# A change to a kernel

A Trainium2 kernel in raw Bass. Each change is traced through the code before it is run; then its result is given, and at the end why.

## The inputs

From the reference program:

~~~python
D_MODEL = 1024
BATCH = 1
SEQ = 256
DEPTH = 2
CHUNK = 64
RET_HEADS = 4
RET_DK = 128
RET_DV = 256
CA_HEADS = 8
CA_DH = 64
CA_LEFT_CHUNKS = 8
REL_CLIP = 256
DA_HEADS = 4
DA_DH = 64
Q_BLOCK = 128
FFN_HIDDEN = -(-8 * D_MODEL // (3 * 256)) * 256
ROPE_THETA = 10000.0
LN_EPS = 1e-5
NEG_INF = -1e30
DEEPNORM_ALPHA = (2.0 * DEPTH) ** 0.25
DEEPNORM_BETA = (8.0 * DEPTH) ** -0.25
N_BRANCHES = 3
RET_QK_W = RET_HEADS * RET_DK
RET_V_W = RET_HEADS * RET_DV
CA_W = CA_HEADS * CA_DH
DA_QK_W = 2 * DA_HEADS * DA_DH
DA_V_W = DA_HEADS * 2 * DA_DH
IN_WIDTHS = (RET_QK_W, RET_QK_W, RET_V_W, RET_V_W, CA_W, CA_W, CA_W, DA_QK_W, DA_QK_W, DA_V_W, N_BRANCHES * D_MODEL)
IN_IS_VALUE = (False, False, True, False, False, False, True, False, False, True, False)
IN_TOTAL = sum(IN_WIDTHS)
PLE_DIM = 256
D_FF = 2752
M_HEADS = 4
M_HEAD_DIM = 256
M_WIDTH = M_HEADS * M_HEAD_DIM
M_CHUNK = 64
CONV_K = 4
A_Q_HEADS = 16
A_KV_HEADS = 4
A_HEAD_DIM = 64
WINDOW = 128
EPS = 1e-6
def setup_inputs(seed=0):
    out = dict(first_inputs(seed))
    for name, value in second_inputs(seed + 1).items():
        if name != "x":
            out[name + "_2"] = value
    return out
def setup_inputs(seed=0):
    import zlib
    import numpy as np
    out = dict(_drawn_inputs(seed))
    spreads = {}
    factors = {'ret_norm_g': 8.0,
     'ca_rel_bias': 8.0,
     'da_lambda_q1': 8.0,
     'da_lambda_k1': 2.721,
     'da_lambda_q2': 7.694,
     'da_lambda_k2': 7.15,
     'da_norm_g': 8.0,
     'w_branch_b': 4.731,
     'b_merge': 8.0,
     'ffn1_norm_2': 3.943,
     'mix_norm_2': 3.29,
     'm_conv_b_2': 54.379,
     'm_igate_b_2': 200.0,
     'm_out_norm_2': 5.442,
     'a_q_norm_2': 8.0,
     'a_k_norm_2': 8.0,
     'a_sinks_2': 27.095,
     'ffn2_norm_2': 4.027,
     'ple_norm_2': 36.626}
    for name, (base, spread) in spreads.items():
        noise = np.random.default_rng([zlib.crc32(name.encode()), seed]).standard_normal(out[name].shape)
        drawn = base * np.exp(spread * noise) if base else spread * noise
        out[name] = __import__('jax').numpy.asarray(drawn.astype(out[name].dtype))
    for name, factor in factors.items():
        out[name] = (out[name] * factor).astype(out[name].dtype)
    return out
~~~

## The kernel

This version passes the check below. Parts that the changes do not touch are left out, as marked.

~~~python
import math
from contextlib import ExitStack
import concourse.bass as bass
import numpy as np
from concourse import mybir
F32 = mybir.dt.float32
F32R = mybir.dt.float32r
I32 = mybir.dt.int32
ALU = mybir.AluOpType
ACT = mybir.ActivationFunctionType
AXX = mybir.AxisListType.X
P = 128
S = 256
R = S // P
D = 1024
KT = D // P
# ... lines 17 to 25 stand in the diff
DH, DDH = 4, 64
# ... lines 27 to 32 left out
MH, MDH = 4, 256
CONV_K = 4
AH, AKV, ADH = 16, 4, 64
# ... lines 36 to 47 stand in the diff
        self.dst = dst
        self.first = first
        self.form = form
        self.g = g
        self.gate = gate
        self.h = h
        self.half = half
        self.heads = heads
        self.i = i
        self.j = j
        self.kept = kept
        self.kg = kg
        self.kind = kind
        self.kt0 = kt0
        self.last = last
        self.last_chunks = last_chunks
        self.lhs = lhs
        self.m = m
        self.made = made
        self.n = n
        self.new = new
        self.nk = nk
        self.nth = nth
        self.o = o
# ... lines 72 to 78 stand in the diff
        self.s = s
        self.scale = scale
        self.slot = slot
        self.src = src
        self.t = t
        self.table = table
        self.tile = tile
        self.u = u
        self.which = which
        self.width = width
class Plan:
    def __init__(self):
        self.steps = []
        self.units = []
        self.t = self.s = self.o = self.rows = self.roped = self.probs = self.n_gate = 0
        self.d = [0, 0]
        self.cc = {}
# ... lines 96 to 101 stand in the diff
    def next_t(self):
        self.t += 1
        return self.t - 1
    def next_s(self):
        self.s += 1
        return self.s - 1
    def next_o(self):
        self.o += 1
        return self.o - 1
    def unit(self, w, lhs, kt0, nk, n, pair, nth, first, last, after_t, form="rows"):
        u = len(self.units)
        self.units.append((w, kt0, nk, n))
        self.add("unit", u=u, lhs=lhs, kt0=kt0, nk=nk, n=n, pair=pair, nth=nth, first=first, last=last,
                 after_t=after_t, form=form)
        return u
# ... lines 117 to 128 stand in the diff
    def split_rows(src, dst, nkt, scale=1.0, rows=0, after_o=0):
        for r in range(R):
            for kg in range(0, nkt, 4):
                last = p.next_t()
                p.add("split", t=last, src=src, dst=dst, tile=r, kg=kg, scale=scale, rows=rows, after_o=after_o)
        return last
# ... lines 135 to 137 left out
    t_x = split_rows("x", "x", KT)
    p.add("lambda")
    q = {}
    for i, (name, c0, buf, off) in enumerate([
# ... lines 142 to 144 left out
        if name in ("rq", "rk"):
            q[name + "_rope"] = p.add("rope", of=q[name], src=buf, heads=RH, half=RDK // 2, table="ret", n=p.count("roped"))
# ... lines 147 to 162 stand in the diff
        if i >= 1:
# ... lines 164 to 175 stand in the diff
            p.add("ca_s", h=i, s=p.next_s(), after_t=t_c)
# ... lines 177 to 186 left out
    t_b = split_rows("cq", "ob", 4, after_o=o + 1)
    for src in ("dq", "dk"):
# ... lines 189 to 191 left out
    for i in range(DH + 2):
# ... lines 193 to 196 left out
        if 1 <= i <= DH:
            tt[i - 1] = p.next_t()
            p.add("probs_T", h=i - 1, t=tt[i - 1], of="da", n=i, slot=(2 * (i - 1)) % 4)
        if i >= 2:
# ... lines 201 to 214 stand in the diff
        p.add("resid", c=c, n=j, old=ALPHA, new=1.0)
    p.add("norm", which=0, rows=p.count("rows"))
# ... lines 217 to 220 left out
def plan_ffn(p, w_gate, w_up, w_down, width, up_at, t_x, old=1.0, new=0.5):
    nch = -(-width // 256)
    turned = None
    for c in range(nch + 1):
        if c < nch:
# ... lines 226 to 232 left out
            made = ch
        if c >= 1:
            pw = min(256, width - 256 * (c - 1))
            turned = p.next_t()
            p.add("split_act", t=turned, i=c - 1, width=pw, made=before)
        before = made
# ... lines 239 to 246 stand in the diff
    for j in range(2):
        p.add("resid", c=Step(u=ends[j], pair=j, nth=nth[j]), n=j, old=old, new=new)
def plan_block2():
    p = Plan()
    def split_rows(src, dst, nkt, scale=1.0, rows=0, after_o=0):
        for r in range(R):
            for kg in range(0, nkt, 4):
                last = p.next_t()
                p.add("split", t=last, src=src, dst=dst, tile=r, kg=kg, scale=scale, rows=rows, after_o=after_o)
        return last
# ... lines 257 to 259 left out
    def ffn(name, which):
        plan_ffn(p, name + "_w_gate", name + "_w_up", name + "_w_down", F2, None, rms(which))
# ... lines 262 to 329 stand in the diff
        p.add("resid", c=c, n=j, old=1.0, new=1.0)
    ffn("ffn2", 2)
# ... lines 332 to 341 stand in the diff
        self.nc, self.base, self.end = nc, base, end
    def at(self, name, offset, shape, dt=F32):
# ... lines 344 to 346 left out
        return self.nc.alloc_sbuf_tensor_at(name, list(shape), dt, offset=self.base + offset), offset + size
def build(nc, plan1, plan2, a):
    plans = [plan1, plan2]
    with ExitStack() as ctx:
        def sem(name):
            return ctx.enter_context(nc.semaphore(name))
        psum = [ctx.enter_context(nc.psum_tensor(f"bank{i}", [P, 512], F32)) for i in range(8)]
        DB, TB, SB, OB = psum[0:4], psum[4:6], psum[6], psum[7]
        w_loaded = [sem(f"w_loaded{i}") for i in range(NRAW)]
# ... lines 356 to 360 left out
        d_done = [sem(f"d_done{i}") for i in range(4)]
# ... lines 362 to 364 left out
        s_ready = sem("s_ready")
# ... lines 366 to 368 left out
        rows = sem("rows")
        roped = sem("roped")
        tanh_done = sem("tanh_done")
        maxed = sem("maxed")
        soft = sem("soft")
        mixed = sem("mixed")
        gates = sem("gates")
        silu = sem("silu")
# ... lines 377 to 387 stand in the diff
        squared = sem("squared")
        summed = sem("summed")
# ... lines 390 to 396 stand in the diff
        p_bias = sem("p_bias")
# ... lines 398 to 419 left out
        def buf(name, shape, dt=F32, at=None):
            nonlocal o
            if at is None:
                b[name], o = mem.at(name, o, shape, dt)
            else:
                b[name], end = mem.at(name, at, shape, dt)
                return end
        q0 = o
# ... lines 428 to 431 left out
        c0 = o
# ... lines 433 to 435 left out
        for n in ("dq", "dk", "dv"):
            buf(n, [P, R, 512])
# ... lines 438 to 443 stand in the diff
        buf("oc_l", [P, 4, S], F32R, at=end)
        end = buf("act_h", [P, 22, S], F32R, at=q0)
# ... lines 446 to 461 left out
        end = buf("ffn_s", [P, 2, R, 256], at=g0)
        buf("ffn_a", [P, 2, R, 256], at=end)
# ... lines 464 to 477 stand in the diff
        buf("aqT", [P, 8, S])
# ... lines 479 to 481 left out
        end = buf("ib", [P, R, MH, P], at=m_o0)
        buf("lfb", [P, R, MH, P], at=end)
        buf("Pn2", [P, 4, 384])
# ... lines 485 to 490 stand in the diff
        buf("gain", [P, 2, D])
# ... lines 492 to 506 left out
        rc, c1, v, y, tn = scr[:, 64:80], scr[:, 80:84], scr[:, 84:124], scr[:, 124:164], scr[:, 164:204]
# ... lines 508 to 531 left out
        for block_no, plan in enumerate(plans):
# ... lines 533 to 538 left out
            with nc.Fori(0, DEPTH) as layer:
                with nc.Block() as block:
# ... lines 541 to 553 left out
                        def link(ins):
                            chain[0] += 1
                            ins.then_inc(pool_chain, 1)
                            pool.wait_ge(pool_chain, chain[0])
# ... lines 558 to 614 left out
                    def _(act):
                        chain = [0]
                        def link(ins):
                            chain[0] += 1
                            ins.then_inc(act_chain, 1)
                            act.wait_ge(act_chain, chain[0])
# ... lines 621 to 643 left out
                        for st in steps:
# ... lines 645 to 688 left out
                            elif k in ("ca_s", "da_s"):
                                n = st.h if k == "ca_s" else st.g
                                act.wait_ge(maxed, n + 1 + (CH if k == "da_s" else 0))
# ... lines 692 to 696 left out
                                last.then_inc(soft, 1)
                            elif k == "probs_T":
                                act.wait_ge(t_ready[st.t % 2], st.t // 2 + 1)
# ... lines 700 to 706 stand in the diff
                                act.activation(lamv[:, 2:4], lamv[:, 0:2], ACT.Exp).then_inc(lam_exp, 1)
# ... lines 708 to 714 stand in the diff
                                    for bank in range(4):
                                        act.wait_ge(d_done[bank], st.last_chunks[bank // 2] + 1)
# ... lines 717 to 719 left out
                                if st.which < 3:
                                    act.wait_ge(rows, st.rows)
# ... lines 722 to 728 left out
                            elif k == "m_log":
                                act.wait_ge(logs, 1)
                                act.activation(lnf, absf, ACT.Exp, scale=-1.0).then_inc(logs, 1)
# ... lines 732 to 738 stand in the diff
                                act.wait_ge(unit_done, st.c.u + 1)
                                for r in range(R):
                                    bank = DB[2 * st.c.pair + r]
                                    link(act.activation(b["aqk"][:, r, 1024:1280], bank[:, 0:256], ACT.Copy))
                                    act.activation(b["av"][:, r, :], bank[:, 256:512], ACT.Copy)\
# ... lines 744 to 757 stand in the diff
                                last.then_inc(soft, 1)
# ... lines 759 to 761 left out
                            elif k == "m_pv":
                                act.wait_ge(o_ready, st.o + 1)
                                act.wait_ge(rec_done, st.h + 1)
                                for r in range(R):
                                    scale = rec2[:, 4 * r + st.h:4 * r + st.h + 1]
                                    link(act.activation(b["junk2"][:, :], OB[:, r * MDH:(r + 1) * MDH], ACT.Square, scale=scale,
                                                        accum_out=ss2[:, 2 * st.h + r:2 * st.h + r + 1]))
                                for r in range(R):
                                    scale = rec2[:, 4 * r + st.h:4 * r + st.h + 1]
# ... lines 771 to 773 left out
                            elif k == "m_fin":
                                act.wait_ge(rows, st.rows)
                                act.dma_start(b["gain"][:, 0, :], row("gain_ffn2")).then_inc(p_gain[0], 16)
                            elif k == "a_turn":
                                act.wait_ge(t_ready[st.t % 2], st.t // 2 + 1)
                                dst = b["akT"][:, :, :] if st.half == 2 else b["aqT"][:, 4 * st.half:4 * st.half + 4, :]
                                act.activation(dst[:, :, st.tile * P:st.tile * P + P],
# ... lines 781 to 787 stand in the diff
                                    last = act.activation(part, part, ACT.Exp, bias=nmx2[:, at:at + 1],
# ... lines 789 to 791 left out
                                last.then_inc(soft, 1)
# ... lines 793 to 798 left out
                    def _(dve):
                        chain = [0]
                        def link(ins):
                            chain[0] += 1
                            ins.then_inc(dve_chain, 1)
                            dve.wait_ge(dve_chain, chain[0])
# ... lines 805 to 823 left out
                        for st in steps:
# ... lines 825 to 856 left out
                                    dve.scalar_tensor_tensor(dst, b["gt"][:, st.j, r, :], 1.0, DB[bank][:, :], ALU.add,
                                                             ALU.mult).then_inc(d_done[bank], 1)
# ... lines 859 to 915 left out
                            elif k == "da_fin":
# ... lines 917 to 924 left out
                                last.then_inc(rows, 1)
                            elif k == "gate":
                                dve.wait_ge(unit_done, st.c.u + 1)
                                dve.wait_ge(p_gate, 16)
# ... lines 929 to 942 stand in the diff
                                    if st.b:
                                        dve.wait_ge(d_done[bank], st.c.nth + 1)
                                        last = dve.tensor_tensor(m, m, g, ALU.add)
                                        if st.rows and r == R - 1:
                                            last.then_inc(rows, 1)
                            elif k == "resid":
                                dve.wait_ge(unit_done, st.c.u + 1)
                                for r in range(R):
# ... lines 951 to 956 left out
                                    ins.then_inc(d_done[bank], 1)
                            elif k == "norm":
                                for bank in range(4):
                                    dve.wait_ge(d_done[bank], st.last_chunks[bank // 2] + 1)
                                dve.wait_ge(p_norm, 16 * (st.which + 1))
# ... lines 962 to 967 left out
                                for r in range(R):
# ... lines 969 to 972 left out
# ... lines 973 to 982 stand in the diff
                                slot, count = {0: (0, 1), 1: (1, 1), 2: (0, 3), 3: (1, 2)}[st.which]
                                dve.wait_ge(p_gain[slot], 16 * count)
# ... lines 985 to 987 left out
                                last.then_inc(rows, 1)
# ... lines 989 to 992 left out
                            elif k == "m_log":
                                dve.wait_ge(unit_done, st.c.u + 1)
                                dve.wait_ge(p_vec, 16)
                                for r in range(R):
                                    bank = 2 * st.c.pair + r
                                    dve.tensor_tensor(ifv[:, 8 * r:8 * r + 8], DB[bank][:, 0:8], b["vec2"][:, 144:152], ALU.add)\
                                       .then_inc(d_done[bank], 1)
# ... lines 1000 to 1008 left out
                            elif k == "conv":
                                dve.wait_ge(unit_done, st.c.u + 1)
                                dve.wait_ge(p_conv, 16)
                                for ct in range(2):
# ... lines 1013 to 1016 left out
                                    for back in (1, 2, 3):
                                        ins = dve.scalar_tensor_tensor(t[:, back:S], DB[bank][:, 0:S - back],
                                                                       w[:, 3 - back:4 - back], t[:, back:S], ALU.mult, ALU.add)
# ... lines 1020 to 1029 stand in the diff
                                last = dve.scalar_tensor_tensor(t, b["gt"][:, st.i % 2, :, 0:256], 1.0, t, ALU.add, ALU.mult)
                                last.then_inc(conv_out, 1)
                            elif k == "a_norm":
                                for r in range(R):
                                    dve.wait_ge(squared, r + 1)
                                    dve.tensor_reduce(ssq[:, 20 * r:20 * r + 20], b["sq"][:, :].rearrange(
                                        "p (h k) -> p h k", h=AH + AKV), AXX, ALU.add).then_inc(summed, 1)
# ... lines 1037 to 1039 left out
                            elif k == "m_gate":
# ... lines 1041 to 1047 stand in the diff
                                dve.wait_ge(s_ready, st.s + 1)
                                dve.wait_ge(p_bias, 16)
# ... lines 1050 to 1055 left out
                                                         0.0, ALU.add, ALU.max, mx2[:, h:h + 1]).then_inc(s_done, 1)
# ... lines 1057 to 1067 stand in the diff
                                    ins = dve.tensor_tensor_reduce(b["Pn"][:, h, part], SB[:, part], b["Pn"][:, h, part],
# ... lines 1069 to 1077 left out
                            elif k == "m_fin":
# ... lines 1079 to 1086 left out
                                last.then_inc(rows, 1)
# ... lines 1088 to 1093 stand in the diff
                                dve.tensor_tensor_reduce(b["Pn"][:, n % 4, 256:384], SB[:, 256:384], b["masks"][:, 1, 128:256],
# ... lines 1095 to 1103 left out
                                ins.then_inc(maxed, 1)
                            elif k == "aa_out":
# ... lines 1106 to 1112 stand in the diff
                                for r in range(R):
                                    dst = b["aqk"][:, r, ADH * g:ADH * g + 256].rearrange("p (h n) -> p h n", h=4)
# ... lines 1115 to 1117 left out
                            elif k in ("merge2", "ple"):
                                dve.wait_ge(unit_done, st.c.u + 1)
                                for r in range(R):
# ... lines 1121 to 1142 stand in the diff
                                    dve.wait_ge(silu, 2 * st.m + r + 1)
                                    if st.width < 256:
                                        dve.memset(b["ffn_a"][:, st.i % 2, r, st.width:256], 0.0)
                                    dve.tensor_tensor(b["ffn_a"][:, st.i % 2, r, 0:st.width], b["ffn_s"][:, st.i % 2, r, 0:st.width],
                                                      DB[bank][:, st.width:2 * st.width], ALU.mult).then_inc(d_done[bank], 1)
                    @block.tensor
                    def _(pe):
# ... lines 1150 to 1153 left out
                        for st in steps:
                            k = st.kind
                            if k == "unit":
                                if st.first and st.nth:
                                    for r in range(R):
                                        pe.wait_ge(d_done[2 * st.pair + r], st.nth)
# ... lines 1160 to 1164 left out
                                lh, ll = split_of[st.lhs]
                                s = st.u % NS
# ... lines 1167 to 1178 stand in the diff
                                    out = DB[2 * st.pair + r][:, 0:st.n]
                                    for i in range(st.nk):
                                        kt = st.kt0 + i
                                        h, lo = lh[:, kt, r * P:r * P + P], ll[:, kt, r * P:r * P + P]
                                        w_h, w_l = wh[:, s, i * st.n:(i + 1) * st.n], wl[:, s, i * st.n:(i + 1) * st.n]
# ... lines 1184 to 1187 left out
                            elif k in ("split", "split_act", "turn", "a_turn", "probs_T"):
# ... lines 1189 to 1191 left out
                                if k == "split":
                                    if st.rows:
                                        pe.wait_ge(rows, st.rows)
# ... lines 1195 to 1206 left out
                                        src = [b["aqk"][:, st.tile, (4 * st.half + i) * P:(4 * st.half + i + 1) * P] for i in range(4)]
# ... lines 1208 to 1355 left out
    rope = np.zeros((S, 2, 96), f)
    for d, at in ((RDK, 0), (DDH, RDK // 2)):
# ... lines 1358 to 1373 left out
    at = 0
# ... lines 1375 to 1392 left out
    last_chunks = [0, 0]
    o = 0
    for st in p.steps:
        if st.kind in ("split", "split_act"):
# ... lines 1397 to 1411 left out
        if st.kind in ("norm", "rms"):
# ... lines 1413 to 1415 left out
        if st.kind in ("ret_fin", "da_fin", "m_fin"):
# ... lines 1417 to 1453 left out
~~~

## The check

Each version is built for the chip and then run in the instruction-level simulator with its race detector on. The run must end, and the outputs must be finite and agree with the reference within bounds. A version can fail by a data race, a semaphore race, a deadlock, NaN or inf, wrong values, a read of memory that it has not written, or a refusal by the build. The simulator fills memory that was never written with NaN and refuses most reads of bytes that still belong to an earlier tile.

## Change 1, to the kernel above

~~~diff
--- before.py
+++ after.py
@@ -17,9 +17,9 @@
 DEPTH = 2
 CHUNK = 64
 NEG = -1e30
-UNIT = 2048
-NRAW = 3
-NS = 2
+UNIT = 1024
+NRAW = 6
+NS = 4
 RH, RDK, RDV = 4, 128, 256
 CH, CDH = 8, 64
 GH = 8
@@ -36,12 +36,13 @@
 WINDOW = 128
 PLE = 256
 class Step:
-    def __init__(self, after_t=None, b=None, c=None, dst=None, first=None, form=None, g=None,
-                 gate=None, h=None, half=None, heads=None, i=None, j=None, kept=None, kg=None,
-                 kind=None, kt0=None, last=None, last_chunks=None, lhs=None, m=None, made=None,
-                 n=None, new=None, nk=None, nth=None, o=None, of=None, off=None, old=None,
-                 after_o=None, pair=None, roped=None, rows=None, s=None, scale=None, slot=None,
+    def __init__(self, after_o=None, after_t=None, b=None, c=None, dst=None, first=None, form=None,
+                 g=None, gate=None, h=None, half=None, heads=None, i=None, j=None, kept=None,
+                 kg=None, kind=None, kt0=None, last=None, last_chunks=None, lhs=None, m=None,
+                 made=None, n=None, new=None, nk=None, nth=None, o=None, of=None, off=None,
+                 old=None, pair=None, roped=None, rows=None, s=None, scale=None, slot=None,
                  src=None, t=None, table=None, tile=None, u=None, which=None, width=None):
+        self.after_o = after_o
         self.after_t = after_t
         self.b = b
         self.c = c
@@ -72,7 +73,6 @@
         self.of = of
         self.off = off
         self.old = old
-        self.after_o = after_o
         self.pair = pair
         self.roped = roped
         self.rows = rows
@@ -96,6 +96,19 @@
     def add(self, kind, **kw):
         self.steps.append(Step(kind=kind, **kw))
         return self.steps[-1]
+    def begin(self):
+        kept, self.steps = self.steps, []
+        return kept
+    def weave(self, before, dense, side):
+        n, done, put = sum(st.kind == "unit" for st in dense), 0, 0
+        self.steps = before
+        for st in dense:
+            self.steps.append(st)
+            if st.kind == "unit":
+                done += 1
+                upto = len(side) * done // n
+                self.steps += side[put:upto]
+                put = upto
     def count(self, name):
         self.cc[name] = self.cc.get(name, 0) + 1
         return self.cc[name]
@@ -117,12 +130,12 @@
     def next_d(self, pair):
         self.d[pair] += 1
         return self.d[pair] - 1
-    def chunk(self, w, lhs, nkt, n, pair, after_t, kmax=None):
+    def chunk(self, w, lhs, nkt, n, pair, after_t, form="rows"):
         nth = self.next_d(pair)
-        per = UNIT // 512
+        per = UNIT // n
         groups = [(k, min(per, nkt - k)) for k in range(0, nkt, per)]
         for i, (k0, nk) in enumerate(groups):
-            u = self.unit(w, lhs, k0, nk, n, pair, nth, i == 0, i == len(groups) - 1, after_t)
+            u = self.unit(w, lhs, k0, nk, n, pair, nth, i == 0, i == len(groups) - 1, after_t, form)
         return Step(u=u, pair=pair, nth=nth)
 def plan_block1():
     p = Plan()
@@ -147,16 +160,19 @@
     for j in range(2):
         c = p.chunk(("w_in", [(2048 + 512 * j, 2560 + 512 * j)]), "x", KT, 512, j, t_x)
         p.add("ret_gate", c=c, j=j)
+    before = p.begin()
+    for base, names in ((3072, ("cq", "ck", "cv")), (4608, ("dq", "dk", "dv"))):
+        for i, name in enumerate(names):
+            c = p.chunk(("w_in", [(base + 512 * i, base + 512 * i + 512)]), "x", KT, 512, len(q) % 2, t_x)
+            q[name] = p.add("keep", c=c, dst=name, off=0)
+            if name in ("dq", "dk"):
+                q[name + "_rope"] = p.add("rope", of=q[name], src=name, heads=GH, half=DDH // 2, table="da",
+                                          n=p.count("roped"))
+    dense = p.begin()
     for src in ("rq", "rk"):
         for r in range(R):
             t_r = p.next_t()
             p.add("turn", t=t_r, src=src, dst="qT" if src == "rq" else "kT", tile=r, roped=q[src + "_rope"].n, kept=None)
-    def keep3(names, base, rope):
-        for i, name in enumerate(names):
-            c = p.chunk(("w_in", [(base + 512 * i, base + 512 * i + 512)]), "x", KT, 512, i % 2, t_x)
-            q[name] = p.add("keep", c=c, dst=name, off=0)
-            if rope and i < 2:
-                q[name + "_rope"] = p.add("rope", of=q[name], src=name, heads=GH, half=DDH // 2, table="da", n=p.count("roped"))
     for i in range(RH + 1):
         if i < RH:
             q["ret_s", i] = p.add("ret_s", h=i, s=p.next_s(), after_t=t_r)
@@ -164,12 +180,27 @@
             p.add("ret_pv", h=i - 1, s=q["ret_s", i - 1].s, o=p.next_o(), kept=(q["rv0"], q["rv1"]))
     p.add("ret_fin", rows=p.count("rows"))
     t_a = split_rows("rg", "oa", KT, rows=p.cc["rows"])
-    keep3(("cq", "ck", "cv"), 3072, False)
+    p.weave(before, dense, p.begin())
+    def gate(b, j, pair):
+        c0 = 6144 + b * D + 512 * j
+        c = p.chunk(("w_in", [(c0, c0 + 512)]), "x", KT, 512, pair, t_x)
+        p.add("gate", c=c, b=b, j=j, n=p.count("gates"))
+    def merge(b, j, w, lhs, nkt, t_l, pair):
+        c = p.chunk((w, [(512 * j, 512 * j + 512)]), lhs, nkt, 512, pair, t_l)
+        p.add("merge", c=c, b=b, j=j, n=2 * b + j + 1, rows=p.count("rows") if b == 2 and j == 1 else None)
+    before = p.begin()
+    for j in range(2):
+        gate(0, j, j)
+    for j in range(2):
+        merge(0, j, "w_branch_a", "oa", KT, t_a, j)
+    for b in (1, 2):
+        for j in range(2):
+            gate(b, j, j)
+    dense = p.begin()
     for src in ("cq", "ck"):
         for r in range(R):
             t_c = p.next_t()
             p.add("turn", t=t_c, src=src, dst="qT" if src == "cq" else "kT", tile=r, roped=None, kept=q[src])
-    keep3(("dq", "dk", "dv"), 4608, True)
     tt = {}
     for i in range(CH + 2):
         if i < CH:
@@ -201,14 +232,10 @@
             p.add("da_pv", h=i - 2, o=p.next_o(), t=tt[i - 2], kept=q["dv"])
     p.add("da_fin", rows=p.count("rows"))
     t_c2 = split_rows("dq", "oc", 4, rows=p.cc["rows"])
-    for b, (w, lhs, nkt, t_l) in enumerate((("w_branch_a", "oa", KT, t_a), ("w_branch_b", "ob", 4, t_b),
-                                             ("w_branch_c", "oc", 4, t_c2))):
+    p.weave(before, dense, p.begin())
+    for b, w, lhs, t_l in ((1, "w_branch_b", "ob", t_b), (2, "w_branch_c", "oc", t_c2)):
         for j in range(2):
-            c0 = 6144 + b * D + 512 * j
-            cg = p.chunk(("w_in", [(c0, c0 + 512)]), "x", KT, 512, 0, t_x)
-            p.add("gate", c=cg, b=b, j=j, n=p.count("gates"))
-            cp = p.chunk((w, [(512 * j, 512 * j + 512)]), lhs, nkt, 512, 1, t_l)
-            p.add("merge", c=cp, b=b, j=j, n=p.cc["gates"], rows=p.count("rows") if b == 2 and j == 1 else None)
+            merge(b, j, w, lhs, 4, t_l, j)
     t_m = split_rows("merged", "x", KT, scale=0.5, rows=p.cc["rows"])
     for j in range(2):
         c = p.chunk(("w_out", [(512 * j, 512 * j + 512)]), "x", KT, 512, j, t_m)
@@ -239,8 +266,8 @@
     kt = -(-width // P)
     nth = [p.next_d(0), p.next_d(1)]
     ends = [0, 0]
-    for k0 in range(0, kt, 4):
-        nk = min(4, kt - k0)
+    for k0 in range(0, kt, UNIT // 512):
+        nk = min(UNIT // 512, kt - k0)
         for j in range(2):
             ends[j] = p.unit((w_down, [(512 * j, 512 * j + 512)]), "act", k0, nk, 512, j, nth[j], k0 == 0,
                              k0 + nk == kt, turned)
@@ -262,68 +289,83 @@
     p.add("p_split")
     ffn("ffn1", 0)
     t_x = rms(1)
-    c = p.next_d(0)
-    u = p.unit(("w_in", [(4096, 4104)]), "x", 0, KT, 8, 0, c, True, True, t_x)
-    p.add("m_log", c=Step(u=u, pair=0, nth=c))
+    def kept_rows(name, c0, dst, off, pair):
+        c = p.chunk(("w_in", [(c0, c0 + 512)]), "x", KT, 512, pair, t_x)
+        q[name] = p.add("keep_kv" if name == "akv" else "keep", c=c, dst=dst, off=off)
+    def convolved(i, pair):
+        c = p.chunk(("w_in", [(256 * i, 256 * i + 256)]), "x", KT, 256, pair, t_x, form="features")
+        p.add("conv", c=c, i=i)
+        q["conv", i] = c
     q = {}
-    for i in range(9):
-        if i < 8:
-            pair = (i + 1) % 2
-            nth = p.next_d(pair)
-            u = p.unit(("w_in", [(256 * i, 256 * i + 256)]), "x", 0, KT, 256, pair, nth, True, True, t_x, form="features")
-            q["conv", i] = p.add("conv", c=Step(u=u, pair=pair, nth=nth), i=i)
-        if i >= 1:
-            p.add("conv_silu", i=i - 1)
-    pair = 1
-    for i, (name, c0, dst, off) in enumerate([
-            ("aq0", 4104, "aqk", 0), ("aq1", 4616, "aqk", 512), ("akv", 5128, "aqk", 1024),
-            ("mv0", 2048, "mv", 0), ("mv1", 2560, "mv", 512)]):
-        c = p.chunk(("w_in", [(c0, c0 + 512)]), "x", KT, 512, (i + 1) % 2, t_x)
-        q[name] = p.add("keep_kv" if name == "akv" else "keep", c=c, dst=dst, off=off)
-        if name == "akv":
-            p.add("a_norm", kept=(q["aq0"], q["aq1"], q["akv"]))
+    c = p.chunk(("w_in", [(4096, 4104)]), "x", KT, 8, 0, t_x)
+    p.add("m_log", c=c)
+    for i, (name, c0, dst, off) in enumerate([("aq0", 4104, "aqk", 0), ("aq1", 4616, "aqk", 512),
+                                              ("akv", 5128, "aqk", 1024)]):
+        kept_rows(name, c0, dst, off, (i + 1) % 2)
+    p.add("a_norm", kept=(q["aq0"], q["aq1"], q["akv"]))
+    before = p.begin()
+    for i in range(4):
+        for k in range(2):
+            convolved(2 * i + k, k)
+            if i or k:
+                p.add("conv_silu", i=2 * i + k - 1, c=q["conv", 2 * i + k - 1])
+        if i < 2:
+            kept_rows(f"mv{i}", 2048 + 512 * i, "mv", 512 * i, 0)
+        else:
+            c = p.chunk(("w_in", [(3072 + 512 * (i - 2), 3584 + 512 * (i - 2))]), "x", KT, 512, 0, t_x)
+            p.add("m_gate", c=c, j=i - 2, which="gt_a")
+    p.add("conv_silu", i=7, c=q["conv", 7])
+    dense = p.begin()
+    for r in range(R):
+        for half in range(3):
+            t_a = p.next_t()
+            p.add("a_turn", t=t_a, tile=r, half=half)
+    tt = {}
+    def window_head(i):
+        if i < AH:
+            p.add("aa_s", h=i, s=p.next_s(), after_t=t_a)
+        if 1 <= i <= AH:
+            tt[i - 1] = p.next_t()
+            p.add("probs_T", h=i - 1, t=tt[i - 1], of="aa", n=i, slot=(i - 1) % 4)
+        if i >= 2:
+            h = i - 2
+            if h % 4 == 0:
+                q["o"] = p.next_o()
+            p.add("aa_pv", h=h, o=q["o"], t=tt[h], kept=q["akv"])
+            if h % 4 == 3:
+                p.add("aa_out", h=h, o=q["o"])
+    for i in range(AH + 2):
+        window_head(i)
+    t_a2 = split_rows("aqk", "ha", KT, after_o=q["o"] + 1)
+    p.weave(before, dense, p.begin())
+    before = p.begin()
+    gates2 = []
+    for of, which, c0 in (("hm", "gt", 5640), ("ha", "gt_a", 6664)):
+        for j in range(2):
+            cg = p.chunk(("w_in", [(c0 + 512 * j, c0 + 512 * j + 512)]), "x", KT, 512, j, t_x)
+            p.add("gate2", c=cg, of=of, which=which, j=j)
+            gates2.append(cg)
     for j in range(2):
-        c = p.chunk(("w_in", [(3072 + 512 * j, 3584 + 512 * j)]), "x", KT, 512, j, t_x)
-        p.add("m_gate", c=c, j=j)
-    tt = {}
+        cp = p.chunk(("w_branch_a", [(512 * j, 512 * j + 512)]), "ha", KT, 512, j, t_a2)
+        p.add("merge2", c=cp, gate=gates2[2 + j], which="gt_a", j=j, first=True)
+    dense = p.begin()
     for h in range(MH):
         p.add("m_arow", h=h, s=p.next_s())
     p.add("m_floor")
     for i in range(MH + 2):
         if i < MH:
             p.add("m_s", h=i, s=p.next_s())
-            s_of = p.s
         if 1 <= i <= MH:
             tt[i - 1] = p.next_t()
-            p.add("probs_T", h=i - 1, t=tt[i - 1], of="m", n=MH + i, slot=i - 1)
+            p.add("probs_T", h=i - 1, t=tt[i - 1], of="m", n=MH + AH + i, slot=i - 1)
         if i >= 2:
             p.add("m_pv", h=i - 2, o=p.next_o(), t=tt[i - 2], kept=(q["mv0"], q["mv1"]))
     p.add("m_fin", rows=p.count("rows"))
     t_m = split_rows("mo", "hm", KT, rows=p.cc["rows"])
-    for r in range(R):
-        for half in range(3):
-            t_a = p.next_t()
-            p.add("a_turn", t=t_a, tile=r, half=half)
-    for i in range(AH + 2):
-        if i < AH:
-            p.add("aa_s", h=i, s=p.next_s(), after_t=t_a)
-        if 1 <= i <= AH:
-            tt[i - 1] = p.next_t()
-            p.add("probs_T", h=i - 1, t=tt[i - 1], of="aa", n=MH + i, slot=(i - 1) % 4)
-        if i >= 2:
-            h = i - 2
-            if h % 4 == 0:
-                o = p.next_o()
-            p.add("aa_pv", h=h, o=o, t=tt[h], kept=q["akv"])
-            if h % 4 == 3:
-                p.add("aa_out", h=h, o=o)
-    t_a2 = split_rows("aqk", "ha", KT, after_o=o + 1)
-    for b, (w, lhs, t_l, c0) in enumerate((("w_branch_m", "hm", t_m, 5640), ("w_branch_a", "ha", t_a2, 6664))):
-        for j in range(2):
-            cg = p.chunk(("w_in", [(c0 + 512 * j, c0 + 512 * j + 512)]), "x", KT, 512, 0, t_x)
-            p.add("gate2", c=cg, j=j)
-            cp = p.chunk((w, [(512 * j, 512 * j + 512)]), lhs, KT, 512, 1, t_l)
-            p.add("merge2", c=cp, gate=cg, b=b, j=j, rows=p.count("rows") if b == 1 and j == 1 else None)
+    p.weave(before, dense, p.begin())
+    for j in range(2):
+        cp = p.chunk(("w_branch_m", [(512 * j, 512 * j + 512)]), "hm", KT, 512, j, t_m)
+        p.add("merge2", c=cp, gate=gates2[j], which="gt", j=j, first=False, rows=p.count("rows") if j == 1 else None)
     t_g = split_rows("merged", "x", KT, scale=0.5, rows=p.cc["rows"])
     for j in range(2):
         c = p.chunk(("w_out", [(512 * j, 512 * j + 512)]), "x", KT, 512, j, t_g)
@@ -332,10 +374,10 @@
     t_p = rms(3)
     for j in range(2):
         cg = p.chunk(("ple_gate_w", [(512 * j, 512 * j + 512)]), "x", KT, 512, 0, t_p)
-        p.add("gate2", c=cg, j=j)
+        p.add("gate2", c=cg, which="gt", j=j)
         nth = p.next_d(1)
         u = p.unit(("ple_proj_w", [(512 * j, 512 * j + 512)]), "p", 0, PLE // P, 512, 1, nth, True, True, None)
-        p.add("ple", c=Step(u=u, pair=1, nth=nth), gate=cg, j=j)
+        p.add("ple", c=Step(u=u, pair=1, nth=nth), gate=cg, which="gt", j=j)
     return p
 class Memory:
     def __init__(self, nc, base, end):
@@ -377,11 +419,9 @@
         lam_dot = sem("lam_dot")
         lam_exp = sem("lam_exp")
         bias_up = sem("bias_up")
-        normed = sem("normed")
         p_ready = sem("p_ready")
         logs = sem("logs")
         spread_out = sem("spread_out")
-        conv_done = sem("conv_done")
         conv_tanh = sem("conv_tanh")
         floored = sem("floored")
         rec_done = sem("rec_done")
@@ -390,7 +430,6 @@
         a_normed = sem("a_normed")
         sumsq = sem("sumsq")
         conv_out = sem("conv_out")
-        merged2_done = sem("merged2_done")
         p_emb = sem("p_emb")
         p_gain = [sem(f"p_gain{i}") for i in range(2)]
         p_conv = sem("p_conv")
@@ -438,6 +477,7 @@
         buf("ret_o", [P, R, D], at=q0)
         end = buf("oa_h", [P, KT, S], F32R, at=q0)
         buf("oa_l", [P, KT, S], F32R, at=end)
+        buf("gt_c", [P, 2, R, 512], at=q0)
         end = buf("ob_h", [P, 4, S], F32R, at=c0 + 4096)
         buf("ob_l", [P, 4, S], F32R, at=end)
         end = buf("oc_h", [P, 4, S], F32R, at=e0 + 4096)
@@ -464,14 +504,13 @@
         buf("junk", [P, 256])
         o1, o = o, q0
         buf("mT", [P, 16, S])
-        mv0 = o
         buf("mv", [P, R, D])
         buf("mo", [P, R, D])
         buf("aqk", [P, R, 1280])
         buf("av", [P, R, 256])
         end = buf("hm_h", [P, KT, S], F32R, at=q0)
         buf("hm_l", [P, KT, S], F32R, at=end)
-        end = buf("ha_h", [P, KT, S], F32R, at=mv0)
+        end = buf("ha_h", [P, KT, S], F32R, at=o)
         buf("ha_l", [P, KT, S], F32R, at=end)
         buf("akd", [P, R, AKV, 2, ADH])
         buf("sq", [P, 1280], at=o)
@@ -485,6 +524,7 @@
         buf("PT2", [P, 2, 384])
         g0 = o
         buf("gt2", [P, 2, R, 512])
+        buf("gt_a", [P, 2, R, 512])
         end = buf("ffn_s2", [P, 2, R, 256], at=g0)
         buf("ffn_a2", [P, 2, R, 256], at=end)
         buf("merged2", [P, R, D])
@@ -700,7 +740,7 @@
                                 act.activation(b["PT"][:, st.h % 2, :], TB[st.t % 2][:, 0:384], ACT.Copy)\
                                    .then_inc(t_done[st.t % 2], 1)
                             elif k == "norm" and st.which == 0:
-                                act.wait_ge(normed, 1)
+                                act.wait_ge(rows, st.rows)
                                 act.dma_start(b["ln"][:, :, :].rearrange("p h n -> p (h n)"), row("ln2")).then_inc(p_norm, 16)
                             elif k == "lambda":
                                 act.wait_ge(lam_dot, 1)
@@ -708,7 +748,7 @@
                             elif k == "gate":
                                 for r in range(R):
                                     act.wait_ge(d_done[2 * st.c.pair + r], st.c.nth + 1)
-                                g = b["gt"][:, st.j, :, :]
+                                g = b["gt_c" if st.b == 2 else "gt"][:, st.j, :, :]
                                 act.activation(g, g, ACT.Tanh, scale=0.5).then_inc(gates, 1)
                             elif k == "rms":
                                 if st.which:
@@ -732,7 +772,8 @@
                                 act.wait_ge(logs, 2)
                                 act.activation(lnf, lnf, ACT.Ln, bias=1.0).then_inc(logs, 1)
                             elif k == "conv_silu":
-                                act.wait_ge(conv_done, st.i + 1)
+                                for ct in range(2):
+                                    act.wait_ge(d_done[2 * st.c.pair + ct], st.c.nth + 1)
                                 act.activation(b["gt"][:, st.i % 2, :, 0:256], b["mT"][:, 2 * st.i:2 * st.i + 2, :], ACT.Tanh,
                                                scale=0.5).then_inc(conv_tanh, 1)
                             elif k == "keep_kv":
@@ -744,14 +785,13 @@
                                        .then_inc(d_done[2 * st.c.pair + r], 1)
                             elif k == "m_gate" or k == "gate2":
                                 act.wait_ge(unit_done, st.c.u + 1)
-                                if k == "gate2":
-                                    if st.n > 2:
-                                        act.wait_ge(merged2_done, st.n - 2)
-                                for r in range(R):
-                                    act.activation(b["gt"][:, st.j, r, :], DB[2 * st.c.pair + r][:, :], ACT.Tanh,
+                                if st.of == "hm":
+                                    act.wait_ge(conv_out, 8)
+                                for r in range(R):
+                                    act.activation(b[st.which][:, st.j, r, :], DB[2 * st.c.pair + r][:, :], ACT.Tanh,
                                                    scale=0.5).then_inc(d_done[2 * st.c.pair + r], 1)
                             elif k == "m_arow":
-                                act.wait_ge(maxed, st.h + 1)
+                                act.wait_ge(maxed, AH + st.h + 1)
                                 for r in (1, 0):
                                     part = b["Pn"][:, st.h, 0:256] if r else b["Pn"][:, st.h, 256:384]
                                     last = act.activation(part, part, ACT.Exp, bias=nmx2[:, 4 * r + st.h:4 * r + st.h + 1])
@@ -781,7 +821,7 @@
                                                TB[st.t % 2][:, :].rearrange("p (k n) -> p k n", k=4), ACT.Copy)\
                                    .then_inc(t_done[st.t % 2], 1)
                             elif k == "aa_s":
-                                act.wait_ge(maxed, MH + st.h + 1)
+                                act.wait_ge(maxed, st.h + 1)
                                 for r in (1, 0):
                                     part = b["Pn"][:, st.h % 4, 0:256] if r else b["Pn"][:, st.h % 4, 256:384]
                                     at = 16 * r + st.h
@@ -929,14 +969,14 @@
                                 at = st.b * D + st.j * 512
                                 for r in range(R):
                                     bank = 2 * st.c.pair + r
-                                    dve.tensor_tensor(b["gt"][:, st.j, r, :], DB[bank][:, :], b["b_merge"][:, at:at + 512],
+                                    dve.tensor_tensor(b["gt_c" if st.b == 2 else "gt"][:, st.j, r, :], DB[bank][:, :], b["b_merge"][:, at:at + 512],
                                                       ALU.add).then_inc(d_done[bank], 1)
                             elif k == "merge":
                                 dve.wait_ge(unit_done, st.c.u + 1)
                                 dve.wait_ge(gates, st.n)
                                 for r in range(R):
                                     bank = 2 * st.c.pair + r
-                                    g = b["gt"][:, st.j, r, :]
+                                    g = b["gt_c" if st.b == 2 else "gt"][:, st.j, r, :]
                                     m = b["merged"][:, r, st.j * 512:(st.j + 1) * 512]
                                     dve.scalar_tensor_tensor(m if st.b == 0 else g, g, 1.0, DB[bank][:, :], ALU.add,
                                                              ALU.mult).then_inc(d_done[bank], 1)
@@ -973,10 +1013,6 @@
                                     if r < R - 1:
                                         link(last)
                                 last.then_inc(rows, 1)
-                                if st.which == 0:
-                                    dve.wait_ge(rows, st.rows)
-                                    link(dve.tensor_copy(tn[:, 0:1], tn[:, 0:1]))
-                                    dve.tensor_copy(tn[:, 0:1], tn[:, 0:1]).then_inc(normed, 1)
                             elif k == "rms":
                                 dve.wait_ge(sumsq, 2 * st.n)
                                 rs = rsqrt(R, ss2[:, 0:R], 1.0 / D, EPS)
@@ -1020,10 +1056,6 @@
                                         if back < 3:
                                             link(ins)
                                     ins.then_inc(d_done[bank], 1)
-                                for ct in range(2):
-                                    dve.wait_ge(d_done[2 * st.c.pair + ct], st.c.nth + 1)
-                                link(dve.tensor_copy(tn[:, 0:1], v[:, 0:1]))
-                                dve.tensor_copy(tn[:, 0:1], v[:, 0:1]).then_inc(conv_done, 1)
                             elif k == "conv_silu":
                                 dve.wait_ge(conv_tanh, st.i + 1)
                                 t = b["mT"][:, 2 * st.i:2 * st.i + 2, :]
@@ -1041,7 +1073,7 @@
                                 dve.wait_ge(p_gain[0], 32)
                                 for r in range(R):
                                     dve.wait_ge(d_done[2 * st.c.pair + r], st.c.nth + 1)
-                                    link(dve.scalar_tensor_tensor(b["mo"][:, r, 512 * st.j:512 * st.j + 512], b["gt"][:, st.j, r, :],
+                                    link(dve.scalar_tensor_tensor(b["mo"][:, r, 512 * st.j:512 * st.j + 512], b["gt_a"][:, st.j, r, :],
                                                                   1.0, b["gain"][:, 0, 512 * st.j:512 * st.j + 512], ALU.add,
                                                                   ALU.mult))
                             elif k == "m_arow":
@@ -1057,11 +1089,11 @@
                                 dve.wait_ge(s_done, st.s + 1)
                                 dve.tensor_scalar(nmx2[:, h:h + 5:4], mx2[:, h:h + 5:4], -1.0, None, ALU.mult).then_inc(maxed, 1)
                             elif k == "m_floor":
-                                dve.wait_ge(maxed, MH)
+                                dve.wait_ge(maxed, AH + MH)
                                 dve.tensor_tensor(fl, nb, nmx2[:, 0:8], ALU.add).then_inc(floored, 1)
                             elif k == "m_s":
                                 dve.wait_ge(s_ready, st.s + 1)
-                                dve.wait_ge(soft, st.h + 1)
+                                dve.wait_ge(soft, AH + st.h + 1)
                                 h = st.h
                                 for r in (1, 0):
                                     part = slice(0, 256) if r else slice(256, 384)
@@ -1088,6 +1120,8 @@
                             elif k == "aa_s":
                                 dve.wait_ge(s_ready, st.s + 1)
                                 n = st.h
+                                if n == 0:
+                                    dve.wait_ge(p_bias, 16)
                                 sink = b["vec2"][:, 128 + n:129 + n]
                                 dve.tensor_tensor_reduce(b["Pn"][:, n % 4, 0:256], SB[:, 0:256], b["masks"][:, 1, :],
                                                          ADH ** -0.5, sink, ALU.add, ALU.max, mx2[:, 16 + n:17 + n])
@@ -1106,7 +1140,7 @@
                                 dve.wait_ge(o_ready, st.o + 1)
                                 g = st.h - 3
                                 r3 = rc[:, 0:8].rearrange("p (r h) -> p r h", r=R)
-                                dve.wait_ge(soft, MH + st.h + 1)
+                                dve.wait_ge(soft, st.h + 1)
                                 link(dve.tensor_tensor(r3, sm2.rearrange("p (r h) -> p r h", r=R)[:, :, g:g + 4],
                                                        es.rearrange("p (r h) -> p r h", r=R), ALU.add))
                                 link(dve.reciprocal(rc[:, 0:8], rc[:, 0:8]))
@@ -1121,22 +1155,20 @@
                                     dve.wait_ge(d_done[2 * st.gate.pair + r], st.gate.nth + 1)
                                 for r in range(R):
                                     bank = 2 * st.c.pair + r
-                                    g = b["gt"][:, st.j, r, :]
+                                    g = b[st.which][:, st.j, r, :]
                                     cols = slice(st.j * 512, (st.j + 1) * 512)
-                                    first = k == "merge2" and st.b == 0
+                                    first = st.first
                                     dve.scalar_tensor_tensor(b["merged"][:, r, cols] if first else g, g, 1.0, DB[bank][:, :],
                                                              ALU.add, ALU.mult).then_inc(d_done[bank], 1)
                                     dve.wait_ge(d_done[bank], st.c.nth + 1)
                                     if k == "ple":
                                         link(dve.scalar_tensor_tensor(x[:, r, cols], g, 0.5, x[:, r, cols], ALU.mult, ALU.add))
-                                    elif st.b:
+                                    elif not first:
                                         last = dve.tensor_tensor(b["merged"][:, r, cols], b["merged"][:, r, cols], g, ALU.add)
                                         if st.rows and r == R - 1:
                                             last.then_inc(rows, 1)
                                         else:
                                             link(last)
-                                link(dve.tensor_copy(tn[:, 0:1], v[:, 0:1]))
-                                dve.tensor_copy(tn[:, 0:1], v[:, 0:1]).then_inc(merged2_done, 1)
                             elif k == "swiglu":
                                 for r in range(R):
                                     bank = 2 * st.c.pair + r
@@ -1167,12 +1199,13 @@
                                 if st.form == "features":
                                     for ct in range(2):
                                         out = DB[2 * st.pair + ct][:, 0:S]
-                                        for kt in range(st.nk):
-                                            at = kt * st.n + ct * P
+                                        for i in range(st.nk):
+                                            kt, at = st.kt0 + i, i * st.n + ct * P
                                             w_h, w_l = wh[:, s, at:at + P], wl[:, s, at:at + P]
-                                            pe.matmul(out, w_h, lh[:, kt, :], start=kt == 0, stop=False)
+                                            pe.matmul(out, w_h, lh[:, kt, :], start=st.first and i == 0, stop=False)
                                             pe.matmul(out, w_h, ll[:, kt, :], start=False, stop=False)
-                                            last = pe.matmul(out, w_l, lh[:, kt, :], start=False, stop=kt == st.nk - 1)
+                                            last = pe.matmul(out, w_l, lh[:, kt, :], start=False,
+                                                             stop=st.last and i == st.nk - 1)
                                     last.then_inc(unit_done, 1)
                                     continue
                                 for r in range(R):
~~~

### Trace

1. The diff in order:
   - `UNIT` 2048→1024, `NRAW` 3→6, `NS` 2→4.
   - `Step` reorders `after_o`.
   - `begin`/`weave` are new, and `chunk` divides `UNIT` by `n` and takes `form`.
   - Block 1 weaves the c/d projections with retention, then gates and `merge(0)` with both attentions. Gates and merges use pair `j`.
   - Down projections group by `UNIT // 512` = 2.
   - Block 2 runs window attention before the m heads, both woven. Offsets of `maxed`, `soft` and `n` change.
   - `normed`, `conv_done` and `merged2_done` go.
   - Buffers: `gt_c` at `q0`, `ha` at the offset of `akd`, new `gt_a`.
   - The features matmul accumulates over several units.

2. Sizes. Old rings: 3·2048 and 2·2048 elements. New rings: 6·1024 and 4·1024, the same bytes. Units fit: n=512, nk=2 gives 1024; n=256, nk=4 gives 1024; n=8, nk=8 gives 64; `ple_proj_w` has nk=2 at 512, giving 1024. A 384-wide up chunk would give per=2, 768. `gt_a` adds 2·2·512·4 = 8192 bytes in block 2. The other sizes and the end of memory are partly left out, so no total can be formed.

3. Unit order. Units are numbered at creation, and `weave` emits `dense` in creation order. Does `side` ever hold a unit? The four side lists hold turns, scores, probabilities, pv, fin, splits and similar steps, but no unit. Order is kept. With `done == n`, `upto = len(side)`, so nothing is dropped. A side step may fall inside an open accumulation in DB, but its matmuls use TB, SB or OB, which are other banks.

4. Features form. A conv chunk is two units, kt0=0 and 4. First: `kt, at = st.kt0 + i, i * st.n + ct * P`, start at i=0 only when `st.first`; the second accumulates kt 4..7 and stops at 7. `conv` waits `st.c.u + 1`, the second unit. ct 0 and ct 1 are different banks, so one start does not clear the other's bits.

5. Block 1 `gt`. The gate order gives `n` 1..6 for (0,0),(0,1),(1,0),(1,1),(2,0),(2,1). `merge` uses `2*b+j+1`: 1, 2, then 3, 4, 5, 6. Can gate(1,0) overwrite `gt[0]` before merge(0,0) reads it? Both use pair 0; the first unit of gate(1,0) waits for the previous d_done on banks 0 and 1, which merge(0,0)'s reading instruction increments. It cannot.

6. `gt_c` covers q0..q0+8192, exactly `oa_h` (8·256·4). Its writer, DVE gate(2,j), waits for its own unit_done. The merge(0,·) units come earlier on PE, and the Trainium skill's TensorE page says MATMULs complete in program order, so `oa_h` has been read. `oa` occupied these bytes until after both attentions before, so no attention buffer can sit there. merge(2,j) reads `gt_c` under the same `st.b == 2` test.

7. `merged` in block 1: merge(1,j) leaves its add without an increment. merge(2,j) waits on d_done from a later DVE instruction before adding. The skill calls the VectorE queue strict FIFO, and that wait lies behind the earlier add. The rows count is taken for (2,1) only, after ret_fin and da_fin.

8. Early use of `gt`, `merged`, `b_merge` and the c/d buffers. The printed lines put dq/dk/dv in their own ranges; the lines that size cq/ck/cv are left out. The aliases of `gt` and `merged`, and the step that loads `b_merge`, are left out and not guessed.

9. `normed` removed. ACT now waits `rows, st.rows`; the last normalising instruction increments rows, and earlier ones are linked. The DMA over `ln` follows the last reader.

10. `conv_done` removed. ACT conv_silu(i) waits for both banks' d_done of conv i; earlier steps in each ct are linked. What of `gt[i%2]`, read by DVE conv_silu(i-2)? DVE order is conv0, conv1, silu0, conv2, silu1, conv3, silu2, up to conv7, silu6, silu7. Conv i always lies behind silu(i-2), and its increment comes last. For i=7, silu5 precedes conv7. Closed.

11. `gt_a`. ACT m_gate j writes it, DVE reads it into `mo`, then ACT gate2 "ha" overwrites it. Its d_done comes from ACT and proves nothing about the DVE read. However, ACT gate2 "hm" comes first and waits `conv_out, 8`; the eighth increment is DVE silu7, after DVE m_gate(1), whose operations are linked. That closes the write over a read, and also frees `gt`.

12. `merged2_done` removed. It protected `gt` from a third and fourth gate. Now hm uses `gt` and ha uses `gt_a`, so none of the four overwrites another. The later ple gates follow norms that depend on the merges. merge2 "ha" writes `merged` first; merge2 "hm" adds after a later d_done wait. Rows is counted after m_fin.

13. `ha` spans 16384 bytes from `akd` (4096), then `aqT` (8192), then unprinted space; an `akT` of 4·256·4 = 4096 would end it exactly, though its placement is left out. The split waits `after_o = q["o"]+1`, so the last `aa_out` is done, hence all window scores and key turns. `ib` and `lfb` now live across window attention, at `m_o0`, whose definition is left out. Overlap with `aqT` or `ha` cannot be shown.

14. Counters. Window heads bring `maxed` and `soft` to 16; printed waits are `st.h + 1`. m_arow waits AH+h+1 on `maxed` (17..20), m_floor waits 20, and m_s waits `soft` AH+h+1. All agree. `probs_T` for "m" gets n = 20+i. Formerly m and aa both had 4+i, and aa's other waits show m adds only four to `soft`. The PE line that uses `n` is left out.

15. `Pn` slots: m_arow h writes slot h after s_ready, which PE gives after all window transposes in its own order. DVE aa_s 0 gained `p_bias, 16` before `masks`. `vec2` is covered by the `p_vec` wait in m_log. `st.of`, `st.which`, `st.first` and `c` on conv_silu are set where read; ple's `first` is None, which takes the gate branch as intended. New operands keep their memories and engines.

16. Deadlock. Every printed wait points to a load, an earlier step of the woven list or an earlier part of the same step, and each engine walks that list in order. Merge(0) needs `t_a`, finished in the first weave; merge2 "ha" needs `t_a2`, finished before the second.

17. No printed line carries a fault. The riskiest new access is ACT's gate2 write over `gt_a`, closed by `act.wait_ge(conv_out, 8)`. What remains is hidden placement (`m_o0`, the `gt` aliases) and the hidden use of `n`. The forecast is a pass.

Verdict before the run: it passes the check (chance of passing: 75 in 100).

### Result

The version passed the check.

## Why change 1 passed

A near version failed with a data race:

~~~text
RaceCondition: Single-core race (core 0)
READ(masks_125) without proper synchronization with prior op WRITE(masks_125) that updates p_bias to 16, but this READ only waited on p_bias >= 0 since its last clear or decrement (32 increments before that are not counted). The prior op is SDMA packets on HWDGE queue of Activation (qActDynamicHW) engines 0,1,2,3,4,5,6,7,8,9,10,11,12,13,14,15 (#19 on engine 0).
Prior Instruction I-8002 : ACT DMACopy out=[dt.float32@masks_125_set:[[768, 128], [1, 768]]] in=[dt.float32@in_masks_set:[[768, 128], [1, 768]]] queue=qActDynamicHW mode=Copy oob_is_err=True cce_op=AluOpType.bypass single_packet=False ant_dge_precooked=True  update:S[p_bias]+=16
[cut]
~~~

From that version to this one (the hunks that bear on the fault; 3 others are left out):

~~~diff
--- before.py
+++ after.py
@@ -1122,4 +1121,6 @@
                                 dve.wait_ge(s_ready, st.s + 1)
                                 n = st.h
+                                if n == 0:
+                                    dve.wait_ge(p_bias, 16)
                                 sink = b["vec2"][:, 128 + n:129 + n]
                                 dve.tensor_tensor_reduce(b["Pn"][:, n % 4, 0:256], SB[:, 0:256], b["masks"][:, 1, :],
~~~

The easiest place to break was the new order in block 2. Window attention now comes before the m heads, so `aa_s` makes the first read of `b["masks"]`. In the kernel before the change, the m heads came first. Their step on the vector queue ran `dve.wait_ge(p_bias, 16)` after its `s_ready` wait, and `aa_s` stood behind it.

With the order turned, that wait comes too late. This version adds `if n == 0:` and `dve.wait_ge(p_bias, 16)` before the first `tensor_tensor_reduce`. Later heads lie behind it on the same queue, which the PSUM page calls strict FIFO.

The near version lacks those two lines. Its message names a READ of `masks_125` against the WRITE that "updates p_bias to 16", by I-8002, an ACT DMACopy, and says the read "only waited on p_bias >= 0". The message cuts off before naming the reader. The differing lines make the first window heads the likely one.

The deciding rule comes from the message and agrees with the DMA page: the data has landed only once the full increment of 16 has arrived, so here the read must stand behind a wait that shows it. The score matmuls' `s_ready` says nothing about that DMA. Stale masks on a chip: not run.

The trace in hindsight. The forecast was right. Step 15 decided the case the near run exposes: `aa_s` 0 "gained `p_bias, 16` before `masks`". It did not say why the wait became necessary, namely that the m heads' wait now stands later. Steps 4, 5, 10 and 11 closed the accumulation, `gt` and `gt_a` risks with printed lines, and their counts hold on recounting.

Step 14 left open the unprinted use of `n` by `probs_T`: the old window value, 4+i, does match `soft` after four m increments, so only the m value remains unexplained. Steps 2, 8 and 13 left total space, the `gt` aliases and `m_o0` open. The pass settles these for the build and simulator only.

To carry over. When phases that share a DMA-loaded table are reordered, find which step now reads the table first on each engine, and check that the wait on the load's completion semaphore stands before that read instead of in the phase that used to come first.
